# A change to a kernel

A Trainium2 kernel in Tile. Each change is traced through the code before it is run; then its result is given, and at the end why.

## The inputs

From the reference program:

~~~python
D_MODEL = 1024
BATCH = 1
SEQ = 512
DEPTH = 1
D_MIX = D_MODEL
D_HYENA = D_MIX // 2
D_ATTN = D_MIX - D_HYENA
HEAD_DIM = 64
N_HEADS = D_ATTN // HEAD_DIM
HYENA_ORDER = 2
SHORT_CONV = 3
FILTER_EMB = 33
FILTER_BANDS = (FILTER_EMB - 1) // 2
FILTER_WIDTH = 64
N_DIRS = 2
DECAY_TARGET = 1e-2
FAST_DECAY_PCT = 0.3
SLOW_DECAY_PCT = 1.5
DILATED_PATTERNS = ((128, 1), (512, 4), (2048, 16))
D_FF = 2816
RMS_EPS = 1e-6
NEG_INF = -1e30
kernel_name = "hybrid_hyena_dilated_attn_macaron_block"
_drawn_inputs = setup_inputs
def setup_inputs(seed: int = 0) -> dict:
    key = jax.random.key(seed)
    ks = jax.random.split(key, 32)
    f32 = jnp.float32
    nrm = lambda k, shape, s: jax.random.normal(k, shape, f32) * s
    gain = lambda k, n: 1.0 + 0.02 * jax.random.normal(k, (n,), f32)
    D, F = D_MODEL, D_FF
    return {
        "x": jax.random.normal(ks[0], (BATCH, SEQ, D), f32),
        "ffn1_norm_g": gain(ks[1], D),
        "ffn1_w_gate": nrm(ks[2], (D, F), D ** -0.5),
        "ffn1_w_up": nrm(ks[3], (D, F), D ** -0.5),
        "ffn1_w_down": nrm(ks[4], (F, D), F ** -0.5),
        "mix_norm_g": gain(ks[5], D),
        "w_in": nrm(ks[6], (D, 3 * D_HYENA + 3 * D_ATTN), D ** -0.5),
        "hy_conv_w": nrm(ks[7], (SHORT_CONV, 3 * D_HYENA), SHORT_CONV ** -0.5),
        "hy_conv_b": nrm(ks[8], (3 * D_HYENA,), 0.02),
        "hy_filt_w1": nrm(ks[9], (FILTER_EMB, FILTER_WIDTH), FILTER_EMB ** -0.5),
        "hy_filt_b1": nrm(ks[10], (FILTER_WIDTH,), 0.1),
        "hy_filt_w2": nrm(ks[11], (FILTER_WIDTH, FILTER_WIDTH), FILTER_WIDTH ** -0.5),
        "hy_filt_b2": nrm(ks[12], (FILTER_WIDTH,), 0.1),
        "hy_filt_w3": nrm(ks[13], (FILTER_WIDTH, FILTER_WIDTH), FILTER_WIDTH ** -0.5),
        "hy_filt_b3": nrm(ks[14], (FILTER_WIDTH,), 0.1),
        "hy_filt_w_out": nrm(ks[15], (FILTER_WIDTH, HYENA_ORDER * N_DIRS * D_HYENA), 0.1 * FILTER_WIDTH ** -0.5),
        "hy_filt_freq": 1.0 + 0.1 * jax.random.normal(ks[16], (FILTER_WIDTH,), f32),
        "hy_filt_skip": nrm(ks[17], (HYENA_ORDER, D_HYENA), 0.5),
        "hy_out_norm_g": gain(ks[18], D_HYENA),
        "attn_out_norm_g": gain(ks[19], D_ATTN),
        "w_out": nrm(ks[20], (D_MIX, D), D_MIX ** -0.5),
        "ffn2_norm_g": gain(ks[21], D),
        "ffn2_w_gate": nrm(ks[22], (D, F), D ** -0.5),
        "ffn2_w_up": nrm(ks[23], (D, F), D ** -0.5),
        "ffn2_w_down": nrm(ks[24], (F, D), F ** -0.5),
        "final_norm_g": gain(ks[25], D),
    }
def setup_inputs(seed=0):
    import zlib
    import numpy as np
    out = dict(_drawn_inputs(seed))
    spreads = {}
    factors = {'ffn1_norm_g': 4.625,
     'hy_out_norm_g': 6.678,
     'attn_out_norm_g': 5.939,
     'ffn2_norm_g': 8.0,
     'final_norm_g': 2.796}
    for name, (base, spread) in spreads.items():
        noise = np.random.default_rng([zlib.crc32(name.encode()), seed]).standard_normal(out[name].shape)
        drawn = base * np.exp(spread * noise) if base else spread * noise
        out[name] = __import__('jax').numpy.asarray(drawn.astype(out[name].dtype))
    for name, factor in factors.items():
        out[name] = (out[name] * factor).astype(out[name].dtype)
    return out
~~~

## The kernel

This version passes the check below.

~~~python
import math
from contextlib import ExitStack
import numpy as np
import concourse.bass as bass
import concourse.tile as tile
from concourse import mybir
from concourse.masks import make_identity
from concourse._compat import with_exitstack
F32 = mybir.dt.float32
F32R = mybir.dt.float32r
AF = mybir.ActivationFunctionType
ALU = mybir.AluOpType
PSUM = bass.MemoryType.PSUM
DRAM = bass.MemoryType.DRAM
P = 128
S = 512
D = 1024
DT = D // P
FF = 2816
FT = FF // P
HALF = FT // 2
C = 512
CT = C // P
HD = 64
NH = 8
EPS = 1e-6
BIG = 1e30
PAIRS = ((0, 2), (1, 3))
EMB = 33
FW = 64
CW = 256
NG1, NGM, NGH, NGA, NG2, NGF, NCW, NCB = 0, 8, 16, 20, 24, 32, 40, 76
NCOL = 88
WR, WB, HQ, SB, UC, ZB, X1B = 2, 3, 3, 3, 3, 3, 3
TWO_PI = 2.0 * math.pi
SLOW = 1.1
class Ctx:
    pass
class Event:
    t = None
class Merge:
    def __init__(self):
        self.clk = {"P": 0.0, "V": 0.0}
        self.live = []
        self.now = 0.0
        self.n = 0
    def spawn(self, gen, prio):
        self.n += 1
        s = [prio, self.n, gen, self.now, None]
        self.live.append(s)
        self._step(s)
    def fire(self, ev):
        ev.t = self.now
    def _step(self, s):
        s[4] = next(s[2], None)
        if s[4] is None:
            self.live.remove(s)
    def run(self):
        while self.live:
            best = None
            for s in list(self.live):
                req = s[4]
                while req is not None and req[0] == "W" and req[1].t is not None:
                    s[3] = self.now = max(s[3], req[1].t)
                    self._step(s)
                    req = s[4]
                if req is None or req[0] == "W":
                    continue
                key = (max(s[3], self.clk[req[0]]), s[0], s[1])
                if best is None or key < best[0]:
                    best = (key, s)
            if best is None:
                if not self.live:
                    break
                if any(s[4][0] != "W" or s[4][1].t is not None for s in self.live):
                    continue
                raise RuntimeError("streams wait for each other")
            (start, _, _), s = best
            req = s[4]
            cost = req[1] * (SLOW if req[0] == "V" else 1.0)
            self.clk[req[0]] = start + cost
            s[3] = self.now = start + cost + (req[2] if len(req) > 2 else 0.4)
            self._step(s)
def mm3(nc, ps, lhs, rhs, start, stop):
    (lh, ll), (rh, rl) = lhs, rhs
    nc.tensor.matmul(ps, lh, rh, start=start, stop=False)
    nc.tensor.matmul(ps, lh, rl, start=False, stop=False)
    nc.tensor.matmul(ps, ll, rh, start=False, stop=stop)
def wblk(w, i, n=P):
    return w[0][:, i * n:(i + 1) * n], w[1][:, i * n:(i + 1) * n]
class Weights:
    def __init__(self, g, srcs):
        self.g, self.srcs = g, srcs
        self.raw, self.hi, self.lo, self.i = {}, {}, {}, 0
    def load(self, i):
        if i < len(self.srcs) and i not in self.raw:
            self.raw[i] = self.g.wp.tile([P, 1024], F32, tag="wr", name="wr", bufs=WR)
            self.g.nc.sync.dma_start(self.raw[i], self.srcs[i])
    def high(self, i):
        if i < len(self.srcs) and i not in self.hi:
            self.load(i)
            self.hi[i] = self.g.wp.tile([P, 1024], F32R, tag="wh", name="wh", bufs=WB)
            self.g.nc.scalar.activation(self.hi[i], self.raw[i], AF.Copy)
    def low(self, i):
        if i < len(self.srcs) and i not in self.lo:
            self.high(i)
            self.lo[i] = self.g.wp.tile([P, 1024], F32R, tag="wl", name="wl", bufs=WB)
            self.g.nc.vector.tensor_tensor(out=self.lo[i], in0=self.raw[i],
                                           in1=self.hi[i].bitcast(F32), op=ALU.subtract)
    def take(self):
        i = self.i
        self.i += 1
        for j in range(i, i + WB - 1):
            self.low(j)
        self.high(i + WB - 1)
        return self.hi[i], self.lo[i]
    def tick(self):
        self.low(self.i + WB - 2)
        for j in range(self.i + WB - 1, self.i + WB - 1 + WR):
            self.load(j)
def gained(g, src, col):
    nc = g.nc
    hi = g.wp.tile([P, S], F32R, tag="xh", name="xh", bufs=DT)
    lo = g.wp.tile([P, S], F32R, tag="xl", name="xl", bufs=DT)
    sc = g.cols[:, col:col + 1]
    nc.scalar.activation(hi, src, AF.Copy, scale=sc)
    nc.vector.scalar_tensor_tensor(out=lo, in0=src, scalar=sc, in1=hi.bitcast(F32),
                                   op0=ALU.mult, op1=ALU.subtract)
    return hi, lo
class SumSq:
    def __init__(self, g):
        self.g, self.acc, self.last = g, None, None
    def add(self, src, last=False):
        g = self.g
        if self.acc is None:
            self.acc = g.wp.tile([P, S], F32, tag="ssq", name="ssq", bufs=2)
            g.nc.scalar.activation(self.acc, src, AF.Square)
            return
        sq = g.wp.tile([P, S], F32, tag="sq", name="sq", bufs=2)
        g.nc.scalar.activation(sq, src, AF.Square)
        if last:
            self.last = sq
        else:
            g.nc.gpsimd.tensor_tensor(out=self.acc, in0=self.acc, in1=sq, op=ALU.add)
    def rstd(self, n, lag, res, m=None, ev=None, keep=True):
        g, nc = self.g, self.g.nc
        yield "V", 0.0, lag
        yield "P", 1.7
        pc = psum(g, "pc")
        parts = [t for t in (self.acc, self.last) if t is not None]
        for b in range(4):
            for i, t in enumerate(parts):
                nc.tensor.matmul(pc[:, b:b + 1], t[:, b * P:(b + 1) * P], g.ones[:, 0:1],
                                 start=i == 0, stop=i == len(parts) - 1)
        yield "V", 0.7, 2.0
        std = g.wp.tile([P, 4], F32, tag="std", name="std", bufs=2)
        nc.scalar.activation(std, pc[:, 0:4], AF.Sqrt, bias=g.eps, scale=1.0 / n)
        rc = g.wp.tile([P, 4], F32, tag="rc", name="rc", bufs=2)
        nc.vector.reciprocal(rc, std)
        dg = g.wp.tile([P, S], F32, tag="sq", name="dg", bufs=2)
        for b in range(4):
            nc.vector.tensor_scalar_mul(dg[:, b * P:(b + 1) * P], g.ident, rc[:, b:b + 1])
        yield "P", 0.9
        pb = psum(g, "pb")
        nc.tensor.matmul(pb, g.ones, dg, start=True, stop=True)
        res["rc"], res["rb"] = rc, pb
        if keep:
            yield "V", 0.0, 0.9
            res["rb"] = g.wp.tile([P, S], F32, tag="rb", name="rb", bufs=2)
            nc.scalar.copy(res["rb"], pb)
        if ev is not None:
            m.fire(ev)
def psum(g, name):
    return g.ps.tile([P, S], F32, tag="ps", name=name)
def ffn(g, m, fp, xg, nrm, nev, done):
    nc = g.nc
    evs = {}
    def evac(ft, pg, pu, ev):
        yield "W", nev
        yield "V", 2.4, 1.0
        rb = nrm["rb"]
        z = fp.tile([P, S], F32, tag="z", name="z", bufs=2)
        u = fp.tile([P, S], F32, tag="u", name="u", bufs=2)
        nc.vector.tensor_tensor(out=z, in0=pg, in1=rb, op=ALU.mult)
        nc.scalar.activation(z, z, AF.Silu)
        nc.vector.tensor_tensor(out=u, in0=pu, in1=rb, op=ALU.mult)
        nc.vector.tensor_tensor(out=u, in0=u, in1=z, op=ALU.mult)
        hi = fp.tile([P, S], F32R, tag="gh", name="gh", bufs=HALF)
        lo = fp.tile([P, S], F32R, tag="gl", name="gl", bufs=HALF)
        nc.scalar.activation(hi, u, AF.Copy)
        nc.vector.tensor_tensor(out=lo, in0=u, in1=hi.bitcast(F32), op=ALU.subtract)
        gt[ft] = (hi, lo)
        m.fire(ev)
    def devac(d, ps, last):
        yield "V", 0.7
        nc.vector.scalar_tensor_tensor(out=g.x[d], in0=ps, scalar=0.5, in1=g.x[d],
                                       op0=ALU.mult, op1=ALU.add)
        if last:
            yield "V", 0.7, 1.0
            done(d)
    gt = {}
    for h in range(2):
        for f in range(HALF):
            pgu = []
            for _ in range(2):
                yield "V", 0.0, 0.0
                wc = g.w.take()
                ps = psum(g, "pgu")
                for k in range(DT):
                    if k == 3:
                        yield "V", 1.15, 0.0
                        g.w.tick()
                    if k % 2 == 0:
                        yield "P", 1.3, 0.0
                    mm3(nc, ps, wblk(wc, k), xg[k], k == 0, k == DT - 1)
                pgu.append(ps)
            ev = evs[h, f] = Event()
            m.spawn(evac(f, *pgu, ev), 0)
        wc, used = None, 8
        for d in range(DT):
            ps = psum(g, "pd")
            for k in range(HALF):
                if used == 8:
                    yield "V", 0.0, 0.0
                    wc, used = g.w.take(), 0
                if used == 3:
                    yield "V", 1.15, 0.0
                    g.w.tick()
                if d == 0:
                    yield "W", evs[h, k]
                yield "P", 0.65, 0.0
                mm3(nc, ps, wblk(wc, used), gt[k], k == 0, k == HALF - 1)
                used += 1
            m.spawn(devac(d, ps, h == 1), 0)
def split_tab(g, pool, name, src):
    nc = g.nc
    raw = g.wp.tile([P, 1024], F32, tag="wr", name="tabraw", bufs=WR)
    nc.sync.dma_start(raw, src)
    hi = pool.tile([P, 1024], F32R, tag=name + "h", name=name + "h", bufs=1)
    lo = pool.tile([P, 1024], F32R, tag=name + "l", name=name + "l", bufs=1)
    nc.scalar.activation(hi, raw, AF.Copy)
    nc.vector.tensor_tensor(out=lo, in0=raw, in1=hi.bitcast(F32), op=ALU.subtract)
    return hi, lo
def sin_layer(g, pool, out, ps, n, b, fr):
    nc = g.nc
    a = pool.tile([P, S], F32, tag="ff", name="fa", bufs=1)
    t = pool.tile([P, S], F32, tag="dec", name="ft", bufs=1)
    nc.vector.tensor_scalar(out=a[:n], in0=ps[:n], scalar1=b, scalar2=fr, op0=ALU.add, op1=ALU.mult)
    magic = 12582912.0
    nc.vector.tensor_scalar(out=t[:n], in0=a[:n], scalar1=1.0 / TWO_PI, scalar2=magic,
                            op0=ALU.mult, op1=ALU.add)
    nc.vector.tensor_scalar_add(t[:n], t[:n], -magic)
    c1 = 6.28125
    c2 = float(np.float32(np.round((TWO_PI - c1) * 2.0 ** 21) / 2.0 ** 21))
    c3 = float(np.float32(TWO_PI - c1 - c2))
    for c in (c1, c2, c3):
        nc.vector.scalar_tensor_tensor(out=a[:n], in0=t[:n], scalar=-c, in1=a[:n],
                                       op0=ALU.mult, op1=ALU.add)
    nc.vector.tensor_scalar(out=a[:n], in0=a[:n], scalar1=3.1415925, scalar2=-3.1415925,
                            op0=ALU.min, op1=ALU.max)
    nc.scalar.activation(out[:n], a[:n], AF.Sin)
def filters(g, pool, tpool, a):
    nc = g.nc
    yield "V", 2.3, 6.0
    g.ftab = split_tab(g, tpool, "ftab", a["ftab"])
    g.itab = split_tab(g, tpool, "itab", a["itab"])
    fq = pool.tile([P, 4], F32, tag="fq", name="fq", bufs=1)
    nc.sync.dma_start(fq, a["fcol"])
    zt = pool.tile([P, S], F32, tag="fr", name="zt", bufs=1)
    nc.sync.dma_start(zt[:EMB], a["zpos"])
    w1 = pool.tile([P, FW], F32, tag="w1", name="w1", bufs=1)
    nc.sync.dma_start(w1[:EMB], a["fw1"])
    w2 = pool.tile([P, 3 * FW], F32, tag="w2", name="w2", bufs=1)
    nc.sync.dma_start(w2[:FW], a["fw23"])
    yield "P", 0.9
    ps = psum(g, "pf")
    nc.tensor.matmul(ps[:FW], w1[:EMB], zt[:EMB], start=True, stop=True)
    yield "V", 4.0, 6.0
    h1 = pool.tile([P, S], F32, tag="fr", name="h1", bufs=1)
    sin_layer(g, pool, h1, ps, FW, fq[:FW, 1:2], fq[:FW, 0:1])
    yield "P", 0.9
    ps = psum(g, "pf")
    nc.tensor.matmul(ps[:FW], w2[:FW, 0:FW], h1[:FW], start=True, stop=True)
    yield "V", 4.0, 6.0
    h2 = pool.tile([P, S], F32, tag="fr", name="h2", bufs=1)
    sin_layer(g, pool, h2, ps, FW, fq[:FW, 2:3], fq[:FW, 0:1])
    yield "P", 0.9
    ps = psum(g, "pf")
    nc.tensor.matmul(ps, w2[:FW, FW:3 * FW], h2[:FW], start=True, stop=True)
    yield "V", 4.0, 6.0
    h3 = pool.tile([P, S], F32, tag="fr", name="h3", bufs=1)
    sin_layer(g, pool, h3, ps, P, fq[:, 3:4], fq[:, 0:1])
    yield "V", 1.0, 2.0
    nc.vector.memset(h3[FW:P, 0:1], 0.0)
    hs = [pool.tile([P, S], F32R, tag=f"hd{i}", name=f"hd{i}", bufs=1) for i in range(4)]
    nc.scalar.activation(hs[0], h3, AF.Copy)
    nc.vector.tensor_tensor(out=hs[1], in0=h3, in1=hs[0].bitcast(F32), op=ALU.subtract)
    for i in range(2):
        nc.scalar.copy(hs[2 + i][0:FW], hs[i][0:FW].bitcast(F32))
        nc.scalar.mul(hs[2 + i][FW:P], hs[i][FW:P].bitcast(F32), -1.0)
    for o in range(2):
        wr = pool.tile([P, C], F32, tag="fr", name="fwr", bufs=1)
        nc.sync.dma_start(wr, a["fwo"][o])
        yield "V", 0.0, 4.0
        wh = pool.tile([P, C], F32R, tag="fwh", name="fwh", bufs=1)
        wl = pool.tile([P, C], F32R, tag="fwl", name="fwl", bufs=1)
        yield "V", 0.6, 1.0
        nc.scalar.activation(wh, wr, AF.Copy)
        nc.vector.tensor_tensor(out=wl, in0=wr, in1=wh.bitcast(F32), op=ALU.subtract)
        sk = pool.tile([P, C], F32, tag="fr", name="sk", bufs=1)
        nc.sync.dma_start(sk[0:1], a["skip"][:, o * C:(o + 1) * C])
        acc = {}
        for r in range(4):
            dec = pool.tile([P, C], F32, tag="dec", name="dec", bufs=1)
            nc.sync.dma_start(dec, a["decay"][r])
            for i in range(2):
                yield "P", 0.65
                ps = psum(g, "pf")
                b = slice(r * P, (r + 1) * P)
                mm3(nc, ps, (hs[2 * i][:, b], hs[2 * i + 1][:, b]), (wh, wl), True, True)
                yield "V", 1.2, 1.2
                f = pool.tile([P, C], F32, tag="ff", name="ff", bufs=1)
                nc.vector.tensor_tensor(out=f, in0=ps, in1=dec, op=ALU.mult)
                if r == 0 and i == 0:
                    nc.vector.scalar_tensor_tensor(out=f[0:1], in0=sk[0:1], scalar=1.0 / 512.0,
                                                   in1=f[0:1], op0=ALU.mult, op1=ALU.add)
                fh = pool.tile([P, C], F32R, tag="fh", name="fh", bufs=1)
                fl = pool.tile([P, C], F32R, tag="fl", name="fl", bufs=1)
                nc.scalar.activation(fh, f, AF.Copy)
                nc.vector.tensor_tensor(out=fl, in0=f, in1=fh.bitcast(F32), op=ALU.subtract)
                for ii in ((i,) if r % 2 == 0 else (i, 1 - i)):
                    yield "P", 0.65
                    ps = psum(g, "pf")
                    t = slice((2 * r + ii) * P, (2 * r + ii + 1) * P)
                    mm3(nc, ps, (g.ftab[0][:, t], g.ftab[1][:, t]), (fh, fl), True, True)
                    yield "V", 0.6
                    hp = lambda n: pool.tile([P, C], F32, tag="H", name="H" + n, bufs=8)
                    if r in (0, 1):
                        acc[r, i, ii] = hp("a")
                        nc.scalar.copy(acc[r, i, ii], ps)
                        continue
                    d = acc[r - 2, i, ii]
                    if i == ii:
                        s = acc[i, ii, r - 2, "s"] = hp("s") if r == 2 else d
                        nc.vector.tensor_tensor(out=s, in0=d, in1=ps, op=ALU.add)
                    if i != ii or r == 2:
                        nc.vector.tensor_tensor(out=d, in0=d, in1=ps, op=ALU.subtract)
        hd = g.hdram[o]
        def put(row, slot, src):
            for h in range(2):
                nc.sync.dma_start(hd[row, h][:, slot * CW:(slot + 1) * CW], src[:, h * CW:(h + 1) * CW])
        for i, row, slot, op, u, v in (
                (0, 0, 0, ALU.add, (0, 0, 0, "s"), (0, 0, 1, "s")),
                (1, 1, 1, ALU.add, (1, 1, 0, "s"), (1, 1, 1, "s")),
                (0, 0, 1, ALU.subtract, (0, 0, 0, "s"), (0, 0, 1, "s")),
                (1, 2, 1, ALU.subtract, (1, 1, 0, "s"), (1, 1, 1, "s")),
                (0, 3, 0, ALU.add, (0, 0, 0), (1, 0, 1)),
                (1, 4, 1, ALU.add, (0, 1, 1), (1, 1, 0)),
                (0, 3, 1, ALU.subtract, (0, 0, 0), (1, 0, 1)),
                (1, 4, 0, ALU.subtract, (1, 1, 0), (0, 1, 1))):
            yield "V", 0.6, 2.0
            ho = pool.tile([P, C], F32, tag=("ff", "dec")[i], name="ho", bufs=1)
            nc.vector.tensor_tensor(out=ho, in0=acc[u], in1=acc[v], op=op)
            put(row, slot, ho)
            if row in (1, 2):
                hn = pool.tile([P, C], F32, tag="hn", name="hn", bufs=1)
                nc.scalar.mul(hn, ho, -1.0)
                put(row, 0, hn)
def conv_tile(g, pool, ps, ft, out):
    nc = g.nc
    u = pool.tile([P, S], F32, tag="ur", name="ur", bufs=3)
    nc.vector.tensor_tensor(out=u, in0=ps, in1=g.nm["rb"], op=ALU.mult)
    w = [g.cols[:, NCW + 12 * i + ft:NCW + 12 * i + ft + 1] for i in range(3)]
    nc.scalar.activation(out, u, AF.Identity, scale=w[1], bias=g.cols[:, NCB + ft:NCB + ft + 1])
    for i, (o0, o1, u0) in ((0, (128, 512, 0)), (0, (1, 128, 384)),
                            (2, (0, 384, 128)), (2, (384, 511, 1))):
        nc.vector.scalar_tensor_tensor(out=out[:, o0:o1], in0=u[:, u0:u0 + o1 - o0], scalar=w[i],
                                       in1=out[:, o0:o1], op0=ALU.mult, op1=ALU.add)
def split_to(g, hi, lo, src):
    g.nc.scalar.activation(hi, src, AF.Copy)
    g.nc.vector.tensor_tensor(out=lo, in0=src, in1=hi.bitcast(F32), op=ALU.subtract)
def to_time(g, srcs, pr):
    ps = psum(g, "ptr")
    for rr in range(2):
        for c in range(2):
            b = PAIRS[pr][rr]
            g.nc.tensor.transpose(ps[:, rr * CW + c * P: rr * CW + (c + 1) * P],
                                  srcs[c][:, b * P:(b + 1) * P], g.ident)
    return ps
def spectrum(g, pool, z, hsrc, half, m, free, freed):
    nc, v = g.nc, g.nc.vector
    tt = lambda o, a, b, op: v.tensor_tensor(out=o, in0=a, in1=b, op=op)
    ADD, SUB, MUL = ALU.add, ALU.subtract, ALU.mult
    xt = lambda n: pool.tile([P, 2 * CW], F32, tag="X", name="X" + n, bufs=8)
    lo_, hi_ = slice(0, CW), slice(CW, 2 * CW)
    def fwd(r):
        zz = z[r % 2]
        b = slice((r // 2) * CW, (r // 2 + 1) * CW)
        ps = psum(g, "pfw")
        for i in range(2):
            t = slice((2 * r + i) * P, (2 * r + i + 1) * P)
            mm3(nc, ps[:, i * CW:(i + 1) * CW], (g.ftab[0][:, t], g.ftab[1][:, t]),
                (zz[0][:, b], zz[1][:, b]), True, True)
        return ps
    yield "P", 1.3
    p0, p2 = fwd(0), fwd(2)
    yield "W", free
    yield "V", 1.2
    d, s = xt("d"), xt("s")
    nc.scalar.copy(d, p0)
    tt(s, d, p2, ADD)
    tt(d, d, p2, SUB)
    yield "P", 1.3
    p1, p3 = fwd(1), fwd(3)
    yield "V", 1.3
    t, e = xt("t"), xt("e")
    nc.scalar.copy(t, p1)
    tt(e, t, p3, SUB)
    tt(t, t, p3, ADD)
    def hload(row):
        h = pool.tile([P, 2 * CW], F32, tag="hq", name="hq", bufs=HQ)
        nc.sync.dma_start(h, hsrc[row, half])
        return h
    v3 = lambda x: x.rearrange("p (i c) -> p i c", i=2)
    swap = lambda x: v3(x)[:, ::-1, :]
    h02 = hload(0)
    y = {}
    for q, op in ((0, ADD), (2, SUB)):
        hi = hload(1 + q // 2)
        yield "V", 2.4
        x = xt("x")
        tt(x, s, t, op)
        m1, m2 = xt("m1"), xt("m2")
        tt(v3(m1), v3(x), h02[:, (q // 2) * CW:(q // 2 + 1) * CW].unsqueeze(1).to_broadcast([P, 2, CW]), MUL)
        tt(v3(m2), swap(x), v3(hi), MUL)
        tt(m1, m1, m2, ADD)
        y[q] = m1
    ha, hb = hload(3), hload(4)
    yield "V", 1.2
    xa = xt("xa")
    tt(v3(xa), v3(d), swap(e), ADD)
    tt(v3(d), v3(d), swap(e), SUB)
    xb = d
    yield "V", 1.8
    m1, m2 = xt("m1"), xt("m2")
    tt(m1, xa, ha, MUL)
    tt(v3(m2), swap(xb), v3(hb), MUL)
    tt(m1, m1, m2, ADD)
    ya = m1
    yield "V", 1.8
    m1, m2 = xt("m1"), xt("m2")
    tt(v3(m1), v3(xb), swap(ha), MUL)
    tt(v3(m2), swap(xa), swap(hb), MUL)
    tt(m1, m1, m2, SUB)
    yb = m1
    yield "V", 1.2
    f, p = xt("f"), xt("p")
    tt(f, y[0], y[2], ADD)
    tt(p, ya, yb, ADD)
    def parts(a, b):
        out = []
        for op in (ADD, SUB):
            s = xt("so")
            tt(v3(s), v3(a), b, op)
            sh = pool.tile([P, 2 * CW], F32R, tag="Sh", name="Sh", bufs=SB)
            nc.scalar.activation(sh, s, AF.Copy)
            out.append((s, sh))
        yield "V", 1.2, 0.2
        res = []
        for s, sh in out:
            sl = pool.tile([P, 2 * CW], F32R, tag="Sl", name="Sl", bufs=SB)
            tt(sl, s, sh.bitcast(F32), SUB)
            res.append(tuple((sh[:, b], sl[:, b]) for b in (lo_, hi_)))
        return res
    yield "V", 1.2
    s0, s2 = yield from parts(f, v3(p))
    yield "S", 0, {0: s0, 2: s2}
    yield "V", 1.2
    tt(y[0], y[0], y[2], SUB)
    tt(ya, ya, yb, SUB)
    yield "V", 1.2
    s1, s3 = yield from parts(y[0], swap(ya))
    m.fire(freed)
    yield "S", 1, {1: s1, 3: s3}
def back(g, sp, pr):
    ps = psum(g, "pbk")
    for rr in range(2):
        r = PAIRS[pr][rr]
        for i in range(2):
            t = slice((2 * r + i) * P, (2 * r + i + 1) * P)
            mm3(g.nc, ps[:, rr * CW:(rr + 1) * CW], (g.itab[0][:, t], g.itab[1][:, t]),
                sp[r][i], i == 0, i == 1)
    return ps
class Mixer:
    def __init__(self, g, m, hp, mid, xg):
        self.g, self.m, self.hp, self.mid, self.xg = g, m, hp, mid, xg
        self.conv = {}
        self.nev = Event()
        self.cev = [Event() for _ in range(12)]
        self.zev = [[Event() for _ in range(2)] for _ in range(2)]
        self.x1ev = [Event() for _ in range(2)]
        self.z = [[None, None], [None, None]]
        self.x1 = [[None, None], [None, None]]
        self.yh = [None] * 4
        self.qk = {}
        self.v = [None] * 4
        self.ssh = SumSq(g)
        self.lock = [Event() for _ in range(5)]
        self.lock[0].t = 0.0
    def proj(self, fts):
        g, nc = self.g, self.g.nc
        for ft in fts:
            yield "V", 0.0, 0.0
            wc = g.w.take()
            ps = psum(g, "pp")
            for k in range(DT):
                if k == 3:
                    yield "V", 1.15, 0.0
                    g.w.tick()
                if k % 2 == 0:
                    yield "P", 1.3, 0.0
                mm3(nc, ps, wblk(wc, k), self.xg[k], k == 0, k == DT - 1)
            self.m.spawn(self.evac(ft, ps), 2)
    def evac(self, ft, ps):
        g, nc = self.g, self.g.nc
        yield "W", self.nev
        if ft < 12:
            yield "V", 0.6, 1.0
            out = (self.hp.tile([P, S], F32, tag="uc", name="uc", bufs=UC) if ft < 8 else
                   self.mid.tile([P, S], F32, tag="yh", name="yh", bufs=4))
            yield "V", 1.6
            conv_tile(g, self.hp, ps, ft, out)
            self.conv[ft] = out
            self.m.fire(self.cev[ft])
            return
        yield "V", 0.65
        t = self.mid.tile([P, S], F32, tag="qk", name="qk", bufs=8)
        if ft < 16:
            nc.vector.scalar_tensor_tensor(out=t, in0=ps, scalar=-0.125, in1=g.nm["rb"],
                                           op0=ALU.mult, op1=ALU.mult)
        else:
            nc.vector.tensor_tensor(out=t, in0=ps, in1=g.nm["rb"], op=ALU.mult)
        self.qk[ft] = t
    def vproj(self):
        g, nc = self.g, self.g.nc
        pv = [psum(g, "pv") for _ in range(4)]
        for c in range(4):
            yield "V", 0.0, 0.0
            wc = g.w.take()
            for k in range(2):
                if k == 1:
                    yield "V", 1.15, 0.0
                    g.w.tick()
                kt = 2 * c + k
                for b in range(4):
                    if b % 2 == 0:
                        yield "P", 1.3, 0.0
                    s = slice(b * P, (b + 1) * P)
                    mm3(nc, pv[b], (self.xg[kt][0][:, s], self.xg[kt][1][:, s]), wblk(wc, k, C),
                        kt == 0, kt == DT - 1)
        yield "W", self.nev
        for b in range(4):
            self.v[b] = self.mid.tile([P, S], F32, tag="v", name="v", bufs=4)
            nc.scalar.activation(self.v[b], pv[b], AF.Copy, scale=g.nm["rc"][:, b:b + 1])
    def gemms(self):
        yield from self.proj(range(0, 4))
        yield from self.proj(range(4, 8))
        yield from self.vproj()
        yield from self.proj(range(12, 20))
        yield from self.proj(range(8, 12))
    def times(self, half, first):
        g, hp = self.g, self.hp
        src = []
        for c in range(2):
            ft = (0 if first else 4) + 2 * half + c
            yield "W", self.cev[ft]
            src.append(self.conv[ft])
        for pr in range(2):
            yield "P", 0.9
            ps = to_time(g, src, pr)
            yield "V", 0.6
            if first:
                zh = hp.tile([P, S], F32R, tag="zh", name="zh", bufs=ZB)
                zl = hp.tile([P, S], F32R, tag="zl", name="zl", bufs=ZB)
                split_to(g, zh, zl, ps)
                self.z[half][pr] = (zh, zl)
                self.m.fire(self.zev[half][pr])
            else:
                t = hp.tile([P, S], F32, tag="x1", name="x1", bufs=X1B)
                g.nc.scalar.copy(t, ps)
                self.x1[half][pr] = t
        if not first:
            self.m.fire(self.x1ev[half])
    def chain(self, half):
        g, nc, hp = self.g, self.g.nc, self.hp
        yield "W", self.zev[half][0]
        yield "W", self.zev[half][1]
        zn = [None, None]
        for req in spectrum(g, hp, self.z[half], g.hdram[0], half, self.m,
                            self.lock[half], self.lock[half + 1]):
            if req[0] != "S":
                yield req
                continue
            _, pr, sp = req
            print("S ready",half,pr,self.m.now, self.m.clk)
            yield "P", 1.3
            print("back",half,pr,self.m.now, self.m.clk)
            ps = back(g, sp, pr)
            yield "W", self.x1ev[half]
            yield "V", 0.6
            f = hp.tile([P, S], F32, tag="ur", name="zf", bufs=3)
            nc.vector.tensor_tensor(out=f, in0=ps, in1=self.x1[half][pr], op=ALU.mult)
            yield "V", 0.6
            zh = hp.tile([P, S], F32R, tag="zh", name="zh", bufs=ZB)
            zl = hp.tile([P, S], F32R, tag="zl", name="zl", bufs=ZB)
            split_to(g, zh, zl, f)
            zn[pr] = (zh, zl)
        yt = [None, None]
        for req in spectrum(g, hp, zn, g.hdram[1], half, self.m,
                            self.lock[half + 2], self.lock[half + 3]):
            if req[0] != "S":
                yield req
                continue
            _, pr, sp = req
            print("S ready",half,pr,self.m.now, self.m.clk)
            yield "P", 1.3
            print("back",half,pr,self.m.now, self.m.clk)
            ps = back(g, sp, pr)
            yield "V", 0.1, 0.8
            yt[pr] = hp.tile([P, S], F32, tag="ur", name="yt", bufs=3)
            nc.scalar.copy(yt[pr], ps)
        for c in range(2):
            yield "W", self.cev[8 + 2 * half + c]
            yield "P", 0.9
            ps = psum(g, "pyt")
            for b in range(4):
                nc.tensor.transpose(
                    ps[:, b * P:(b + 1) * P],
                    yt[b % 2][:, (b // 2) * CW + c * P:(b // 2) * CW + (c + 1) * P], g.ident)
            yield "V", 0.6
            t = self.conv[8 + 2 * half + c]
            nc.vector.tensor_tensor(out=t, in0=ps, in1=t, op=ALU.mult)
            self.yh[2 * half + c] = t
            self.ssh.add(t)
class Attention:
    def __init__(self, g, m, vp, mid, mx, a):
        self.g, self.m, self.vp, self.mid, self.mx, self.a = g, m, vp, mid, mx, a
        self.ya = [None] * 4
        self.ssa = SumSq(g)
        self.vev, self.pev = Event(), [Event() for _ in range(4)]
        self.hev = [Event() for _ in range(NH)]
        self.tev = [Event() for _ in range(NH)]
        self.st = {}
    def prep_v(self):
        vp = self.vp
        self.vh, self.vl = [], []
        for b in range(4):
            yield "V", 0.6, 0.8
            vh = vp.tile([P, S], F32R, tag="uc" if b < 3 else "hq", name="vh", bufs=3)
            vl = vp.tile([P, S], F32R, tag="x1" if b < 3 else "hq", name="vl", bufs=3)
            split_to(self.g, vh, vl, self.mx.v[b])
            self.vh.append(vh)
            self.vl.append(vl)
        self.m.fire(self.vev)
    def prep_qk(self):
        nc, vp = self.g.nc, self.vp
        for pr in range(4):
            if pr > 0:
                yield "W", self.hev[2 * pr - 2]
            q, k = self.mx.qk[12 + pr], self.mx.qk[16 + pr]
            qs, kh, kl = ([vp.tile([P, S], F32R, tag="zl" if e else "zh", name=f"{n}{e}", bufs=ZB)
                           for e in range(2)] for n in ("qs", "kh", "kl"))
            for e in range(2):
                mm, o = slice(e * HD, (e + 1) * HD), slice((1 - e) * HD, (2 - e) * HD)
                yield "V", 1.2, 1.2
                nc.scalar.activation(qs[e][mm], q[mm], AF.Copy)
                nc.scalar.activation(kh[e][mm], k[mm], AF.Copy)
                nc.vector.tensor_tensor(out=qs[e][o], in0=q[mm], in1=qs[e][mm].bitcast(F32),
                                        op=ALU.subtract)
                nc.vector.tensor_tensor(out=kl[e][mm], in0=k[mm], in1=kh[e][mm].bitcast(F32),
                                        op=ALU.subtract)
                nc.gpsimd.dma_start(kh[e][o], kh[e][mm])
                nc.gpsimd.dma_start(kl[e][o], kl[e][mm])
            yield "V", 0.0, 3.0
            self.st[pr] = (qs, kh, kl)
            self.m.fire(self.pev[pr])
    def head(self, h):
        g, nc, vp, a = self.g, self.g.nc, self.vp, self.a
        pr, e = h // 2, h % 2
        if h > 1:
            yield "W", self.tev[h - 2]
        yield "W", self.pev[pr]
        qs, kh, kl = (t[e] for t in self.st[pr])
        pes, dgs = [None] * 4, vp.tile([P, S], F32, tag="ur", name="dga", bufs=3)
        left = [4]
        ev = Event()
        def soft(b, ps, pe):
            yield "V", 0.6, 1.0
            mn = vp.tile([P, 1], F32, tag="mn", name="mn", bufs=8)
            nc.vector.tensor_tensor_reduce(out=pe, in0=ps, in1=pe, scale=1.0, scalar=3e38,
                                           op0=ALU.add, op1=ALU.min, accum_out=mn)
            dn = vp.tile([P, 1], F32, tag="dn", name="dn", bufs=8)
            nc.scalar.activation(pe, pe, AF.Exp, bias=mn, scale=-1.0, accum_out=dn)
            yield "V", 0.25
            nc.vector.reciprocal(dn, dn)
            nc.vector.tensor_scalar_mul(dgs[:, b * P:(b + 1) * P], g.ident, dn)
            pes[b] = pe
            left[0] -= 1
            if left[0] == 0:
                self.m.fire(ev)
        tiles = [vp.tile([P, S], F32, tag="X", name="pe", bufs=8) for _ in range(4)]
        for b, pe in enumerate(tiles):
            nc.sync.dma_start(pe, a["negb"][h, b])
        yield "V", 0.0, 3.0
        for b, pe in enumerate(tiles):
            yield "P", 0.43, 0.0
            ps = psum(g, "pqk")
            lq = qs[:, b * P:(b + 1) * P]
            nc.tensor.matmul(ps, lq, kh, start=True, stop=False)
            nc.tensor.matmul(ps, lq, kl, start=False, stop=True)
            self.m.spawn(soft(b, ps, pe), h)
        self.m.fire(self.hev[h])
        yield "W", ev
        yield "W", self.vev
        po = psum(g, "po")
        def trans(j):
            ps = psum(g, "ppt")
            for b in range(4):
                nc.tensor.matmul(ps[:, b * P:(b + 1) * P], pes[b][:, j * P:(j + 1) * P],
                                 dgs[:, b * P:(b + 1) * P], start=True, stop=True)
            return ps
        for j in range(4):
            yield "P", 0.9
            ps = trans(j)
            if j == 3:
                self.m.fire(self.tev[h])
            yield "V", 0.6, 0.6
            th = vp.tile([P, S], F32R, tag="Sh", name="th", bufs=SB)
            tl = vp.tile([P, S], F32R, tag="Sl", name="tl", bufs=SB)
            split_to(g, th, tl, ps)
            yield "P", 0.65
            vs = slice(pr * P, (pr + 1) * P)
            mm3(nc, po, (self.vh[j][:, vs], self.vl[j][:, vs]), (th, tl), j == 0, j == 3)
        yield "V", 0.1, 0.8
        if e == 0:
            self.ya[pr] = self.mid.tile([P, S], F32, tag="qk", name="ya", bufs=8)
        t = self.ya[pr]
        mm = slice(e * HD, (e + 1) * HD)
        nc.scalar.copy(t[mm], po[mm])
        if e == 1:
            self.ssa.add(t, last=pr == 3)
            self.yag[pr] = gained(g, t, NGA + pr)
            self.m.fire(self.aev[pr])
    def out(self, done):
        g, m, vp = self.g, self.m, self.vp
        nc = g.nc
        self.yag, self.aev = [None] * 4, [Event() for _ in range(4)]
        yhg = []
        for i, t in enumerate(self.mx.yh):
            yield "V", 0.7
            yhg.append(gained(g, t, NGH + i))
        rh, ra, hev, aev = {}, {}, Event(), Event()
        m.spawn(self.mx.ssh.rstd(C, 1.0, rh, m, hev), 20)
        def evac(d, ps, r, ev, last):
            yield "W", ev
            yield "V", 1.2
            t = vp.tile([P, S], F32, tag="hq", name="wt", bufs=HQ)
            nc.vector.tensor_tensor(out=t, in0=ps, in1=r["rb"], op=ALU.mult)
            nc.vector.tensor_tensor(out=g.x[d], in0=g.x[d], in1=t, op=ALU.add)
            if last:
                done(d)
        for part in range(2):
            yg, r, ev = (yhg, rh, hev) if part == 0 else (self.yag, ra, aev)
            for d in range(DT):
                if d % 2 == 0:
                    yield "V", 0.0, 0.0
                    wc = g.w.take()
                else:
                    yield "V", 1.15, 0.0
                    g.w.tick()
                ps = psum(g, "pw")
                for k in range(CT):
                    if part and d == 0:
                        yield "W", self.aev[k]
                    yield "P", 0.65, 0.0
                    mm3(nc, ps, wblk(wc, 4 * (d % 2) + k), yg[k], k == 0, k == CT - 1)
                if part and d == 0:
                    m.spawn(self.ssa.rstd(C, 1.0, ra, m, aev), 0)
                m.spawn(evac(d, ps, r, ev, part == 1), 0)
@with_exitstack
def body(ctx: ExitStack, tc: tile.TileContext, a: dict, out: bass.AP):
    nc = tc.nc
    g = Ctx()
    g.nc = nc
    pool = lambda n, **k: tc.tile_pool(name=n, bufs=1, **k)
    over = dict(reuse_waits="tile")
    g.ps = ctx.enter_context(tc.tile_pool(name="ps", bufs=8, space=PSUM))
    g.wp = ctx.enter_context(pool("wp"))
    dp = ctx.enter_context(pool("dp", space=DRAM))
    g.hdram = [dp.tile([5, 2, P, 2 * CW], F32, tag=f"hd{o}", name=f"hdram{o}") for o in range(2)]
    g.w = Weights(g, [w for n in "1" for w in ffn_weights(a, n)] + mixer_weights(a)
                  + [w for n in "2" for w in ffn_weights(a, n)])
    g.x = [g.wp.tile([P, S], F32, tag=f"x{d}", name=f"x{d}") for d in range(DT)]
    g.cols = g.wp.tile([P, NCOL], F32, tag="cols", name="cols")
    nc.scalar.dma_start(g.cols, a["cols"])
    g.w.load(0)
    for d in range(DT):
        (nc.scalar if d % 2 else nc.sync).dma_start(g.x[d], a["xT"][d])
    g.w.load(1)
    warm = g.wp.tile([P, 1], F32, tag="warm", name="warm")
    nc.gpsimd.memset(warm, 0.0)
    nc.scalar.activation(warm, warm, AF.Silu)
    g.ident = g.wp.tile([P, P], F32, tag="ident", name="ident")
    make_identity(nc, g.ident)
    g.ones = g.wp.tile([P, P], F32, tag="ones", name="ones")
    nc.vector.memset(g.ones, 1.0)
    g.eps = g.wp.tile([P, 1], F32, tag="eps", name="eps")
    nc.vector.memset(g.eps, EPS)
    right = ExitStack()
    tp = right.enter_context(pool("tp", side="right", **over))
    with pool("f1", **over) as fp, pool("fl", side="right", **over) as flp:
        xg, ss = [], SumSq(g)
        g.w.low(0)
        for d in range(DT):
            xg.append(gained(g, g.x[d], NG1 + d))
        m = Merge()
        n1, nev, ssm = {}, Event(), SumSq(g)
        def norm1():
            for d in range(DT):
                yield "V", 0.0, 1.2
                ss.add(g.x[d])
            yield from ss.rstd(D, 1.5, n1, m, nev)
        xgm = []
        def done1(d):
            ssm.add(g.x[d], last=d == DT - 1)
            xgm.append(gained(g, g.x[d], NGM + d))
        m.spawn(ffn(g, m, fp, xg, n1, nev, done1), 1)
        m.spawn(norm1(), 0)
        m.spawn(filters(g, flp, tp, a), 2)
        m.run(); print("CLK",m.clk)
    mid = right.enter_context(pool("mid", side="right", **over))
    with pool("m1", **over) as hp:
        mx = Mixer(g, m, hp, mid, xgm)
        gem = mx.gemms()
        m.spawn(gem, 5)
        g.nm = {}
        m.spawn(ssm.rstd(D, 3.0, g.nm, m, mx.nev), 0)
        for half in range(2):
            m.spawn(mx.times(half, True), 3)
            m.spawn(mx.chain(half), half)
            m.spawn(mx.times(half, False), 4)
        m.run(); print("CLK",m.clk)
        ss2 = SumSq(g)
        vp = hp
        at = Attention(g, m, vp, mid, mx, a)
        x2 = []
        def done(d):
            ss2.add(g.x[d], last=d == DT - 1)
            x2.append(gained(g, g.x[d], NG2 + d))
        m.spawn(at.prep_v(), 0)
        m.spawn(at.prep_qk(), 0)
        m.spawn(at.out(done), 20)
        for h in range(NH):
            m.spawn(at.head(h), h)
        m.run(); print("CLK",m.clk)
    right.close()
    with pool("f2", **over) as fp:
        ss3 = SumSq(g)
        n2, nev, n3 = {}, Event(), {}
        o = [None] * DT
        def done2(d):
            ss3.add(g.x[d], last=d == DT - 1)
            if d < DT - 1:
                nc.scalar.activation(g.x[d], g.x[d], AF.Copy, scale=g.cols[:, NGF + d:NGF + d + 1])
        m.spawn(ffn(g, m, fp, x2, n2, nev, done2), 1)
        m.spawn(ss2.rstd(D, 2.0, n2, m, nev), 0)
        m.run(); print("CLK",m.clk)
        m.spawn(ss3.rstd(D, 1.0, n3, keep=False), 0)
        m.run(); print("CLK",m.clk)
        for d in range(DT):
            o = fp.tile([P, S], F32, tag="z" if d % 2 else "u", name="o", bufs=2)
            if d < DT - 1:
                nc.vector.tensor_tensor(out=o, in0=g.x[d], in1=n3["rb"], op=ALU.mult)
            else:
                nc.vector.scalar_tensor_tensor(out=o, in0=g.x[d], scalar=g.cols[:, NGF + d:NGF + d + 1],
                                               in1=n3["rb"], op0=ALU.mult, op1=ALU.mult)
            (nc.sync if d % 2 else nc.scalar).dma_start(out[d], o)
def ffn_weights(a, n):
    for h in range(2):
        for f in range(h * HALF, (h + 1) * HALF):
            yield a[f"w{n}g"][f]
            yield a[f"w{n}u"][f]
        for c in range(HALF):
            yield a[f"w{n}d"][h * HALF + c]
def mixer_weights(a):
    win = lambda r: [a["win"][i] for i in r]
    return (win(range(0, 8)) + [a["winv"][c] for c in range(4)] + win(range(12, 20))
            + win(range(8, 12)) + [a["wout"][c] for c in range(8)])
def _order():
    return np.concatenate([np.arange(P) * 4 + r for r in range(4)])
def _constants():
    f = np.float32
    t = _order()
    k = np.arange(P)
    fwd = np.zeros((P, 8, P))
    inv = np.zeros((P, 8, P))
    for r in range(4):
        th = 2 * np.pi * ((2 * k[None, :] + 1) * (4 * np.arange(P)[:, None] + r) % 2048) / 2048
        fwd[:, 2 * r], fwd[:, 2 * r + 1] = np.cos(th), -np.sin(th)
        inv[:, 2 * r], inv[:, 2 * r + 1] = np.cos(th).T, -np.sin(th).T
    step = np.arange(S, dtype=f) / f(S - 1)
    lin = step.copy()
    lin[-1] = 1.0
    bands = (EMB - 1) // 2
    bs = np.arange(bands, dtype=f) / f(bands - 1)
    fr = f(1e-4) * (f(1.0) - bs) + f(bands - 1) * bs
    fr[-1] = bands - 1
    w = (f(2.0 * math.pi) * np.arange(S, dtype=f)) / f(S)
    ang = (fr[None, :] * w[:, None]).astype(f)
    z = np.concatenate([lin[:, None], np.cos(ang), -np.sin(ang)], axis=1).astype(f)
    lo, hi = math.log(1e-2) / 1.5, math.log(1e-2) / 0.3
    cs = np.arange(C, dtype=f) / f(C - 1)
    deltas = f(lo) * (f(1.0) - cs) + f(hi) * cs
    deltas[-1] = hi
    decay = np.exp(-lin[:, None] * np.abs(deltas)[None, :]).astype(f) / f(512.0)
    rel = np.abs(t[:, None] - t[None, :])
    mult = (rel <= 64) * 1 + ((rel % 4 == 0) & (rel <= 256)) * 1 + ((rel % 16 == 0) & (rel <= 1024)) * 1
    negb = np.empty((NH, S, S), f)
    for h in range(NH):
        slope = 2.0 ** (-8.0 * (h + 1) / NH)
        negb[h] = np.where(mult > 0, slope * rel - np.log(np.maximum(mult, 1)), BIG)
    return {
        "ftab": fwd.reshape(P, 8 * P).astype(f), "itab": inv.reshape(P, 8 * P).astype(f),
        "zpos": np.ascontiguousarray(z[t].T), "decay": decay[t].reshape(4, P, C),
        "negb": negb.reshape(NH, 4, P, S),
    }
def _layout(i):
    n = {k: np.asarray(v) for k, v in i.items()}
    t = _order()
    o = dict(_constants())
    o["xT"] = n["x"][0][t].T.reshape(DT, P, S)
    def stationary(w):
        k, m = w.shape
        return w.reshape(k // P, P, m // P, P).transpose(2, 1, 0, 3)
    def down(w):
        b = w.reshape(2, HALF, P, DT, P).transpose(0, 3, 1, 2, 4)
        b = b.reshape(2 * DT * HALF // 8, 8, P, P)
        return b.transpose(0, 2, 1, 3).reshape(-1, P, 1024)
    for f in ("1", "2"):
        o[f"w{f}g"] = stationary(n[f"ffn{f}_w_gate"]).reshape(FT, P, 1024)
        o[f"w{f}u"] = stationary(n[f"ffn{f}_w_up"]).reshape(FT, P, 1024)
        o[f"w{f}d"] = down(n[f"ffn{f}_w_down"])
    o["win"] = stationary(n["w_in"][:, :5 * C]).reshape(20, P, 1024)
    o["winv"] = n["w_in"][:, 5 * C:].reshape(4, 2, P, C).transpose(0, 2, 1, 3).reshape(4, P, 1024)
    wo = n["w_out"].reshape(2, CT, P, DT // 2, 2, P).transpose(0, 3, 2, 4, 1, 5)
    o["wout"] = wo.reshape(DT, P, 1024)
    col = lambda v: v.reshape(-1, P).T
    o["cols"] = np.concatenate(
        [col(n[k]) for k in ("ffn1_norm_g", "mix_norm_g", "hy_out_norm_g", "attn_out_norm_g",
                             "ffn2_norm_g", "final_norm_g")]
        + [col(n["hy_conv_w"][j]) for j in range(3)] + [col(n["hy_conv_b"])], axis=1)
    o["fcol"] = np.stack([np.concatenate([n[k], n[k]]) for k in
                          ("hy_filt_freq", "hy_filt_b1", "hy_filt_b2", "hy_filt_b3")], axis=1)
    o["fw1"] = n["hy_filt_w1"]
    o["fw23"] = np.concatenate([n["hy_filt_w2"], n["hy_filt_w3"], n["hy_filt_w3"]], axis=1)
    o["fwo"] = n["hy_filt_w_out"].reshape(FW, 2, 2, C).transpose(1, 2, 0, 3).reshape(2, P, C)
    o["skip"] = n["hy_filt_skip"].reshape(1, 2 * C)
    return {k: np.ascontiguousarray(v) for k, v in o.items()}
def kernel(**inputs):
    import concourse.bacc as bacc
    from concourse.bass_utils import run_bass_kernel_spmd
    arrays = _layout(inputs)
    nc = bacc.Bacc("TRN2", target_bir_lowering=False, num_devices=1)
    aps = {k: nc.dram_tensor(k, v.shape, mybir.dt.from_np(v.dtype), kind="ExternalInput").ap()
           for k, v in arrays.items()}
    out = nc.dram_tensor("out", (DT, P, S), F32, kind="ExternalOutput").ap()
    with tile.TileContext(nc) as tc:
        body(tc, aps, out)
    r = run_bass_kernel_spmd(nc, [arrays], core_ids=[0])
    got = np.asarray(r.results[0]["out"]).reshape(D, S).T
    y = np.empty((1, S, D), np.float32)
    y[0, _order()] = got
    return y
~~~

## The check

Each version is built for the chip and then run in the instruction-level simulator with its race detector on. The run must end, and the outputs must be finite and agree with the reference within bounds. A version can fail by a data race, a semaphore race, a deadlock, NaN or inf, wrong values, a read of memory that it has not written, or a refusal by the build. The simulator fills memory that was never written with NaN and refuses most reads of bytes that still belong to an earlier tile. Tile gives a tile its slot at its first write; tiles of one tag take their slots in the order in which the code first writes them, while other ready work may be reordered; a deadlock over slots is found when the kernel is built.

## Change 1, to the kernel above

~~~diff
--- before.py
+++ after.py
@@ -115,8 +115,10 @@
         self.high(i + WB - 1)
         return self.hi[i], self.lo[i]
     def tick(self):
-        self.low(self.i + WB - 2)
-        for j in range(self.i + WB - 1, self.i + WB - 1 + WR):
+        i = self.i
+        yield "V", 1.15
+        self.low(i + WB - 2)
+        for j in range(i + WB - 1, i + WB - 1 + WR):
             self.load(j)
 def gained(g, src, col):
     nc = g.nc
@@ -203,13 +205,11 @@
         for f in range(HALF):
             pgu = []
             for _ in range(2):
-                yield "V", 0.0, 0.0
                 wc = g.w.take()
                 ps = psum(g, "pgu")
                 for k in range(DT):
                     if k == 3:
-                        yield "V", 1.15, 0.0
-                        g.w.tick()
+                        m.spawn(g.w.tick(), 0)
                     if k % 2 == 0:
                         yield "P", 1.3, 0.0
                     mm3(nc, ps, wblk(wc, k), xg[k], k == 0, k == DT - 1)
@@ -221,11 +221,9 @@
             ps = psum(g, "pd")
             for k in range(HALF):
                 if used == 8:
-                    yield "V", 0.0, 0.0
                     wc, used = g.w.take(), 0
                 if used == 3:
-                    yield "V", 1.15, 0.0
-                    g.w.tick()
+                    m.spawn(g.w.tick(), 0)
                 if d == 0:
                     yield "W", evs[h, k]
                 yield "P", 0.65, 0.0
@@ -510,13 +508,11 @@
     def proj(self, fts):
         g, nc = self.g, self.g.nc
         for ft in fts:
-            yield "V", 0.0, 0.0
             wc = g.w.take()
             ps = psum(g, "pp")
             for k in range(DT):
                 if k == 3:
-                    yield "V", 1.15, 0.0
-                    g.w.tick()
+                    self.m.spawn(g.w.tick(), 0)
                 if k % 2 == 0:
                     yield "P", 1.3, 0.0
                 mm3(nc, ps, wblk(wc, k), self.xg[k], k == 0, k == DT - 1)
@@ -545,12 +541,10 @@
         g, nc = self.g, self.g.nc
         pv = [psum(g, "pv") for _ in range(4)]
         for c in range(4):
-            yield "V", 0.0, 0.0
             wc = g.w.take()
             for k in range(2):
                 if k == 1:
-                    yield "V", 1.15, 0.0
-                    g.w.tick()
+                    self.m.spawn(g.w.tick(), 0)
                 kt = 2 * c + k
                 for b in range(4):
                     if b % 2 == 0:
@@ -602,9 +596,7 @@
                 yield req
                 continue
             _, pr, sp = req
-            print("S ready",half,pr,self.m.now, self.m.clk)
             yield "P", 1.3
-            print("back",half,pr,self.m.now, self.m.clk)
             ps = back(g, sp, pr)
             yield "W", self.x1ev[half]
             yield "V", 0.6
@@ -622,9 +614,7 @@
                 yield req
                 continue
             _, pr, sp = req
-            print("S ready",half,pr,self.m.now, self.m.clk)
             yield "P", 1.3
-            print("back",half,pr,self.m.now, self.m.clk)
             ps = back(g, sp, pr)
             yield "V", 0.1, 0.8
             yt[pr] = hp.tile([P, S], F32, tag="ur", name="yt", bufs=3)
@@ -773,11 +763,9 @@
             yg, r, ev = (yhg, rh, hev) if part == 0 else (self.yag, ra, aev)
             for d in range(DT):
                 if d % 2 == 0:
-                    yield "V", 0.0, 0.0
                     wc = g.w.take()
                 else:
-                    yield "V", 1.15, 0.0
-                    g.w.tick()
+                    self.m.spawn(g.w.tick(), 0)
                 ps = psum(g, "pw")
                 for k in range(CT):
                     if part and d == 0:
~~~

### Trace

1. Diff, hunk by hunk.
   - `Weights.tick` becomes a generator. It saves `i = self.i`, yields `"V", 1.15`, then calls `low` and `load` (tags `wr` 2 slots, `wh` 3, `wl` 3).
   - `ffn` gate/up loop: the `yield "V", 0.0, 0.0` before `take()` goes, and the tick is spawned at priority 0.
   - `ffn` down loop: the same two edits.
   - `Mixer.proj` and `Mixer.vproj`: the same.
   - `Mixer.chain`: four prints go, with no effect on instructions.
   - `Attention.out`: the V yield before `take()` goes, and so does the V yield of odd `d`. The tick is spawned through `self.m`. `pw` tiles (tag `ps`, 8 slots) are concerned.

2. Is every `tick` call driven, now that it is a generator? There are five callers: two in `ffn`, one each in `proj`, `vproj` and `out`. All are spawned. `spawn` calls `_step`, so `i = self.i` is taken at once. `self.m` exists in `Mixer` and `Attention`, and `m` is an argument of `ffn`. A two-element request is legal: `req[2] if len(req) > 2 else 0.4`.

3. Can a late tick corrupt a weight?
   - First trip: `take()` with i=0 does `low(0)`, `low(1)`, `high(2)` and leaves `self.i`=1. The tick holds i=1, does `low(2)`, then `load(3)` and `load(4)`.
   - If `take()` for 1 comes first, it does `low(2)` and `high(3)`, and the late tick skips `low(2)` by `i not in self.lo`. `load(4)` then takes the `wr` slot of raw 2, whose last reader `low(2)` is already emitted.
   - `high(3)` takes the slot of hi 0, whose matmuls were emitted before `take()` for 1. The middle trip i=50 is the same with 50 added.
   - At the end `i < len(self.srcs)` stops it.
   - `m.run()` loops `while self.live`, so no tick is lost between phases.

4. The first `take()` now runs inside `m.spawn(ffn(...))`, before `m.run()`. The next request there is `yield "P", 1.3, 0.0` at k=0, ahead of any `mm3`. `wp` is open and `xg` is full. Likewise, `gemms` only takes weights before `g.nm = {}` is set; `nm` is read after `yield "W", self.nev`. Nothing is read before it exists.

5. The removed V yields also held PE streams back. Who else needed that gap? All PSUM tiles share `tag="ps"` with `bufs=8`, first written in code order. A product that waits for a norm factor holds its slot until `rstd` has had its own `pc` and `pb`. Each such place is counted below.

6. FFN1: a `pgu` tile costs 4 × 1.3 = 5.2. `norm1` has priority 0 against 1 for `ffn`. It needs about 8 × 1.2 + 1.5 = 11.1 before its `P` request, and wins ties there. About three `pgu` tiles precede `pc`, so 3 + `pc` + `pb` + `pf` fit in 8. FFN2 spawns `ss2.rstd` at priority 0 too, with lag 2.0, so it is closed in the same way.

7. Mixer: `ssm.rstd(D, 3.0, ...)` has priority 0 and `gemms` 5. With lag 3.0, `pc` comes after about one `pp` tile. The conv evacuations at priority 2 get turns, because a chain step leaves `s[3]` 0.4 beyond the V clock and another V stream starts earlier. No eight-tile pile-up could be shown there.

8. Attention, `out`. It is spawned at priority 20, before the heads. After the `yhg` loop it runs `m.spawn(self.mx.ssh.rstd(C, 1.0, rh, m, hev), 20)`. So `rstd` has the same priority 20 and a larger `n`. Its requests are `"V", 0.0, lag`, then `"P", 1.7`, and only after that `pc = psum(g, "pc")`.

9. What does `out` request in part 0 after the change?
   - d=0: `take()`, `psum`, then four `yield "P", 0.65, 0.0`, one `mm3` each, then `evac` spawned, which stops at `yield "W", ev` with `ev = hev`.
   - d=1: the tick is spawned, then four P requests.
   - d=2 to 7 repeat. The `W` on `aev[k]` needs `part` nonzero. Thus there are 32 P requests in a row and no V or W request.

10. Can `rstd` win the PE during these 32? The key is `(max(s[3], self.clk[req[0]]), s[0], s[1])`. After each grant with latency 0.0, `out` has `s[3]` = start + cost = the P clock, and if a head then takes P, the clock moves beyond `s[3]`. So the start of `out` always equals `clk["P"]`. The start of `rstd` is a maximum with that same clock and cannot be smaller. On a tie the priorities are both 20, and `out` has the smaller `n`. `out` wins each time. The first P request after the spawn also comes no later than the one of `rstd`, which still has a V turn and lag 1.0 ahead; an early head or a late clock changes neither comparison.

11. Before the change, `yield "V", 0.0, 0.0` (even d) and `yield "V", 1.15, 0.0` (odd d) took `out` off the PE once per tile. `rstd` could place `pc` and `pb` after a few tiles. Those two lines are gone, and a spawned tick does not stop `out`.

12. Resulting order of first writes under tag `ps`: `pw` d=0, ..., `pw` d=7, with head tiles between them, and `pc` of `ssh.rstd` after all of these. Each part-0 `pw` is released only by `nc.vector.tensor_tensor(out=t, in0=ps, in1=r["rb"], op=ALU.mult)`. `rb` is written by `nc.scalar.copy(res["rb"], pb)`. `pb` needs `dg`, which needs `rc`, then `std`, then `pc`.

13. Slot count: 8 `pw` tiles held = 8 of 8. `pc` needs a ninth. `pc` waits for a `pw` release, that waits for `rb`, and `rb` waits for `pc`. Could reordering help? Tiles of one tag keep the code's order of first writes, so `pc` cannot pass `pw` d=7. Head tiles between them only take slots earlier: if heads hold some, either they drain and the `pw` tiles fill the eight, or the block comes sooner. The 2 KiB tile fills one bank and the Trainium skill's PSUM page gives 8 banks per partition, so there is no spare.

14. Part 1 comes after the cycle. `ssa.rstd` has priority 0 against 20, so it wins PE ties once spawned. No further finding is needed.

15. Weighing: weight rotation, early takes and generator plumbing close. The PSUM cycle in `Attention.out` follows from the deterministic emission order, so it holds on every schedule and should be met when slots are assigned at build. The forecast is a deadlock over the eight `ps` slots, before any value is computed.

Verdict before the run: it deadlocks (chance of passing: 5 in 100).

### Result

The version deadlocked.

~~~text
DeadlockException: Deadlock detected!
Tile pe_4872 (needed by I-4876, InstDMACopy from kernel.py::703) is waiting for a slot of tag 'X' of pool 'm1' (bufs=8); all of that tag's slots are held by pe_4595, pe_4596, pe_4597, pe_4598, pe_4604, pe_4605, pe_4606, pe_4607.
Tile qs0_4947 (needed by I-4956, InstActivation from kernel.py::666) is waiting for a slot of tag 'zh' of pool 'm1' (bufs=3); all of that tag's slots are held by kh0_4669, kl0_4671, qs0_4667.
Tile qs1_4948 (needed by I-4992, InstActivation from kernel.py::666) is waiting for a slot of tag 'zl' of pool 'm1' (bufs=3); all of that tag's slots are held by kh1_4670, kl1_4672, qs1_4668.
Tile ppt_4866 (needed by I-4867, InstMatmult from kernel.py::719) is waiting for a slot of tag 'ps' of pool 'ps' (bufs=8); all of that tag's slots are held by po_4749, po_4800, pw_4626, pw_4639, pw_4716, pw_4739, pw_4782, pw_4825.
Tile wh_5011 (needed by I-5012, InstActivation from kernel.py::103) is waiting for a slot of tag 'wh' (without tag= or offset=, a tile's tag is its name) of pool 'wp' (bufs=3); all of that tag's slots are held by wh_4714, wh_4780, wh_4899.
Tile wr_5638 (needed by I-5639, InstDMACopy from kernel.py::98) is waiting for a slot of tag 'wr' (without tag= or offset=, a tile's tag is its name) of pool 'wp' (bufs=2); all of that tag's slots are held by wr_4831, wr_5006.
If the tiles on a line above must be live at the same time, raise bufs= for their tag or give some of them another tag.
  line 965, in kernel: with tile.TileContext(nc) as tc:
~~~

## Trying a fix

Steps 10 to 13 found it: six `pw` tiles and `po_4749`, `po_4800` hold the eight `ps` slots, so `ppt_4866` waits; the `X`, `zh`, `zl`, `wh` and `wr` lines follow. A repair must place `pc` and `pb` before any `pw`; a wait on `hev` guarantees that.

~~~diff
--- before.py
+++ after.py
@@ -752,4 +752,5 @@
         rh, ra, hev, aev = {}, {}, Event(), Event()
         m.spawn(self.mx.ssh.rstd(C, 1.0, rh, m, hev), 20)
+        yield "W", hev
         def evac(d, ps, r, ev, last):
             yield "W", ev
~~~

`hev` fires only after `pc`, `pb` and the copy to `rb` are emitted, so no part-0 `pw` can wait for a later `ps` tile. `rstd` needs nothing from `out`, so the new wait ends. Spawned ticks stay. Part 1 is the open risk: `ssa.rstd` at priority 0 should place `pb` after about four `pw` tiles, and four plus `pc` and `pb` is six of eight. FFN2, not reached before, counts similarly. Chance of passing: 88 in 100.

The patched version passed the check.

The pass confirms that the wait on `hev` ends and that no later phase deadlocks; the patched version was not run on a chip. It cures the fault and keeps the spawned ticks, but orders more than the slots need: all part-0 products now come after `pc` and `pb` of `ssh.rstd`. "must place `pc` and `pb` before any `pw`" is too strong: the passing kernel let a few `pw` go first. Part 1 still rests on priority 0, without such a wait.

## Why change 1 failed

The rule comes from the text of the check: tiles of one tag are first written in the code's order. The kernel gives `ps` eight slots. Tiles that can be freed only through a later tile of their own tag must therefore leave a slot for that tile and for those first written between.

The passing kernel was protected by `yield "V", 0.0, 0.0` and `yield "V", 1.15, 0.0` in `out`, which took it off the PE and let `rstd` in before the slots were used up.

On a chip. The build stops while the instructions are being ordered, so no program exists and nothing reaches a chip.

The trace in hindsight. Steps 8 to 10 and 12 decided it and hold. One count in step 13 is false as a picture of the block: "8 pw tiles held = 8 of 8"; the message has `po` tiles among the holders, and its listed waiter is a `ppt`, not `pc`. A later sentence of that step allows for head tiles, and its second branch, "the block comes sooner", is what happened: the two `po` could not drain, because they need more `ppt` tiles. Step 11's "after a few tiles" and the clearing of the mixer in step 7 were estimates. The result places the block in the attention phase, and the patched version, which touches only `out`, passed with the other phases as the change left them. No second fault showed.

To carry over. When a change moves the yields of a stream whose tiles can be freed only through a later tile of the same tag made by another stream, replay the merge keys, ties included. Count the tiles of that tag, those of neighbouring streams too, that still hold a slot at each first write up to that later tile's own.
